# A change to a kernel

A Trainium2 kernel in raw Bass. Each change is traced through the code before it is run; then its result is given, and at the end why.

## The inputs

From the reference program:

~~~python
D_MODEL = 1024
BATCH = 1
SEQ = 512
DEPTH = 1
DEC_BATCH = 8
DEC_SEQ = 1
PAST_LEN = 4096
PAGE_SIZE = 128
H_A = 4
DK_A = 128
DV_A = 128
CONV_W = 4
H_B = 4
DK_B = 128
DV_B = 256
ROPE_BASE = 10000.0
CHUNK = 64
N_KEYS = 128
N_EXPERTS = N_KEYS * N_KEYS
PEER_HEADS = 8
PEER_DQ = 256
PEER_TOPK = 16
PEER_BLOCK = 128
EPS = 1e-6
QA = H_A * DK_A
VA = H_A * DV_A
QB = H_B * DK_B
VB = H_B * DV_B
CONV_CH = 2 * QA + VA
IN_SIZES = (CONV_CH, VA, H_A, H_A, QB, QB, VB, VB, D_MODEL, D_MODEL)
IN_DIM = CONV_CH + VA + 2 * H_A + 2 * QB + 2 * VB + 2 * D_MODEL
kernel_name = "hybrid_deltanet_retention_peer_step"
_drawn_inputs = setup_inputs
def setup_inputs(seed: int = 0) -> dict:
    key = jax.random.key(seed)
    ks = jax.random.split(key, 24)
    def nrm(k, shape, scale):
        return jax.random.normal(k, shape, jnp.float32) * scale
    dt = jnp.exp(jax.random.uniform(ks[9], (DEPTH, H_A), jnp.float32, math.log(1e-3), math.log(1e-1)))
    return {
        "x_prompt": nrm(ks[0], (BATCH, SEQ, D_MODEL), 1.0),
        "x_sample": nrm(ks[1], (DEC_BATCH, DEC_SEQ, D_MODEL), 1.0),
        "state_conv_a": nrm(ks[2], (DEPTH, DEC_BATCH, CONV_W - 1, CONV_CH), 1.0),
        "state_delta": nrm(ks[3], (DEPTH, DEC_BATCH, H_A, DK_A, DV_A), DK_A ** -0.5),
        "state_ret": nrm(ks[4], (DEPTH, DEC_BATCH, H_B, DK_B, DV_B), 0.5),
        "norm_mix": 1.0 + nrm(ks[5], (DEPTH, D_MODEL), 0.02),
        "w_in": nrm(ks[6], (DEPTH, D_MODEL, IN_DIM), D_MODEL ** -0.5),
        "conv_w": nrm(ks[7], (DEPTH, CONV_W, CONV_CH), CONV_W ** -0.5),
        "a_log": jnp.log(jax.random.uniform(ks[8], (DEPTH, H_A), jnp.float32, 1.0, 16.0)),
        "dt_bias": dt + jnp.log(-jnp.expm1(-dt)),
        "gn_a": 1.0 + nrm(ks[10], (DEPTH, DV_A), 0.02),
        "gn_b": 1.0 + nrm(ks[11], (DEPTH, DV_B), 0.02),
        "w_br_a": nrm(ks[12], (DEPTH, VA, D_MODEL), VA ** -0.5),
        "w_br_b": nrm(ks[13], (DEPTH, VB, D_MODEL), VB ** -0.5),
        "w_out": nrm(ks[14], (DEPTH, D_MODEL, D_MODEL), D_MODEL ** -0.5),
        "norm_ffn": 1.0 + nrm(ks[15], (DEPTH, D_MODEL), 0.02),
        "peer_wq": nrm(ks[16], (DEPTH, D_MODEL, PEER_HEADS * PEER_DQ), D_MODEL ** -0.5),
        "peer_keys": nrm(ks[17], (DEPTH, PEER_HEADS, 2, N_KEYS, PEER_DQ // 2), (PEER_DQ // 2) ** -0.5),
        "peer_u": nrm(ks[18], (DEPTH, N_EXPERTS, D_MODEL), D_MODEL ** -0.5),
        "peer_v": nrm(ks[19], (DEPTH, N_EXPERTS, D_MODEL), PEER_HEADS ** -0.5),
        "norm_final": 1.0 + nrm(ks[20], (D_MODEL,), 0.02),
    }
def setup_inputs(seed=0):
    import zlib
    import numpy as np
    out = dict(_drawn_inputs(seed))
    spreads = {}
    factors = {'gn_a': 30.494, 'gn_b': 33.738, 'norm_final': 25.67, 'norm_ffn': 13.162}
    for name, (base, spread) in spreads.items():
        noise = np.random.default_rng([zlib.crc32(name.encode()), seed]).standard_normal(out[name].shape)
        drawn = base * np.exp(spread * noise) if base else spread * noise
        out[name] = __import__('jax').numpy.asarray(drawn.astype(out[name].dtype))
    for name, factor in factors.items():
        out[name] = (out[name] * factor).astype(out[name].dtype)
    return out
~~~

## The kernel

This version passes the check below. Parts that the changes do not touch are left out, as marked.

~~~python
import numpy as np
from contextlib import ExitStack
import concourse.bass as bass
from concourse import mybir
F32 = mybir.dt.float32
F32R = mybir.dt.float32r
U32 = mybir.dt.uint32
ALU = mybir.AluOpType
ACT = mybir.ActivationFunctionType
AX = mybir.AxisListType
ds = bass.ds
P = 128
D = 1024
DC = D // P
NP_TOK = 512
NS = 8
T = NP_TOK + NS
HALF = T // 2
NT = 5
ROWS = [P, P, P, P, NS]
# ... lines 21 to 39 left out
NK = 128
PH = 8
TOPK = 16
GROUP = 32
STACK = 2 * GROUP + NS
HP = 2 * PH
WCOLS = 256
LEVELS = 7
HK = PH * TOPK
NE = NK * NK
PER_ROW = HK * NS // P
RING = 7
DEEP = 3
AHEAD = 5
BT = NP_TOK - P
WROW = D + BT
# ... lines 56 to 61 stand in the diff
COPIES = 64
COPY = NE // COPIES
COPY_FROM = {"proj_a": 0, "cv": 12, "dp": 18, "proj_b": 42, "branches": 53, "w_out": 57}
COPY_CHUNKS = {"proj_a": (2, 8), "proj_b": (4, 8), "branches": (4, 8)}
COPY_BEHIND = {"proj_a": 6, "proj_b": 7, "w_out": 7}
SIDE = 2 * H + 2 * DC
# ... lines 68 to 108 left out
def fence(eng, ins, sem, value):
    ins.then_inc(sem, 1)
    eng.wait_ge(sem, value)
class Own:
    def __init__(self, eng, sem):
        self.eng, self.sem, self.n = eng, sem, 0
    def fence(self, ins):
        self.n += 1
        fence(self.eng, ins, self.sem, self.n)
def begin(sp, loads, sem):
    for dst, src in loads:
        sp.dma_start(dst, src).then_inc(sem, 16)
def wait(eng, sem, value):
    if isinstance(value, int) and value <= 0:
        return
    eng.wait_ge(sem, value)
class Core:
    def __init__(self, nc, ctx):
        self.nc, self.ctx = nc, ctx
    def sb(self, name, shape, dt=F32, ctx=None, side=None):
        return (ctx or self.ctx).enter_context(self.nc.sbuf_tensor(name, shape, dt, side=side))
    def sem(self, name):
        self.sems.append(self.nc.alloc_semaphore(name=name))
        return self.sems[-1]
    def copy_values(self, sp, n):
        part = ds(n * COPY, COPY)
        sp.dma_start(self.value_rows[part, P:P + D], self.peer_uv[part, D:2 * D]).then_inc(self.values_copied, 16)
# ... lines 136 to 147 left out
def flat(t):
    return t[:, :, :].rearrange("p a b -> p (a b)")
@phase
def load_constants(k, a):
# ... lines 152 to 174 left out
    with nc.Block() as block:
        @block.sync
        def _(sp):
            sp.dma_start(k.square[:, :], a["c_square"]).then_inc(loaded, 16)
            sp.dma_start(vec_rows[0:DC, :], a["norm_mix"][0].rearrange("(c p) -> c p", p=P)).then_inc(loaded, 16)
            sp.dma_start(vec_rows[DC:2 * DC, :], a["norm_ffn"][0].rearrange("(c p) -> c p", p=P)).then_inc(loaded, 16)
            sp.dma_start(vec_rows[2 * DC:n_conv, :], a["conv_w"][0].rearrange("i (c p) -> (i c) p", p=P)).then_inc(loaded, 16)
            sp.dma_start(vec_rows[n_conv:n_conv + 1, :], a["gn_a"]).then_inc(loaded, 16)
            sp.dma_start(vec_rows[n_conv + 1:nvec, :], a["gn_b"][0].rearrange("(c p) -> c p", p=P)).then_inc(loaded, 16)
            sp.dma_start(k.a_neg[:, :], a["a_log"].to_broadcast([P, H])).then_inc(loaded, 16)
            sp.dma_start(k.dtb[:, :], a["dt_bias"].to_broadcast([P, H])).then_inc(loaded, 16)
# ... lines 186 to 202 left out
def first_norm(k, src, gain, hi, lo, load, extra):
    nc = k.nc
    with ExitStack() as ctx:
        sb = lambda n, s, dt=F32: k.sb("norm1_" + n, s, dt, ctx)
# ... lines 207 to 209 left out
        gain_loaded, stored, cleared, squared, rooted = (k.sem("norm1_" + n) for n in
            ("gain_loaded", "stored", "cleared", "squared", "rooted"))
        own_s, made, turned, hi_done, lo_done = (k.sem("norm1_" + n) for n in
# ... lines 213 to 215 left out
        with nc.Block() as block:
            @block.sync
            def _(sp):
                for t, r in enumerate(ROWS):
                    sp.dma_start(src[0:r, t, :], load[t]).then_inc(loaded[t], 16)
                    if t == 0:
                        sp.dma_start(gains_row[:, :], gain.to_broadcast([P, D])).then_inc(gain_loaded, 16)
# ... lines 223 to 226 left out
            def _(act):
# ... lines 228 to 233 left out
                def upper(t):
                    act.wait_ge(turned, t + 1)
                    act.activation(hi[:, :, tile(t)], x_ps(t), ACT.Copy).then_inc(hi_done, 1)
                act.wait_ge(cleared, 1)
# ... lines 238 to 243 left out
            def _(dve):
                own = Own(dve, own_s)
                def make(t):
# ... lines 247 to 249 left out
                    wait(dve, turned, t - 1)
                    dve.scalar_tensor_tensor(xn[0:r, t % 2, :], src[0:r, t, :], ms[0:r, t:t + 1], gains_row[0:r, :],
                                             ALU.mult, ALU.mult).then_inc(made, 1)
                def lower(t):
                    dve.wait_ge(hi_done, t + 1)
                    dve.tensor_tensor(lo[:, :, tile(t)], x_ps(t), hi[:, :, tile(t)].bitcast(F32),
                                      ALU.subtract).then_inc(lo_done, 1)
                dve.memset(ms[:, :], 0.0).then_inc(cleared, 1)
                dve.wait_ge(gain_loaded, 16)
# ... lines 259 to 280 left out
def stream(k, name, jobs, extra=(), first_raw=None, then=None, beside=(), follow_needs=(), late=()):
    nc = k.nc
    PARTS = 4
    with ExitStack() as ctx:
# ... lines 285 to 306 left out
        def chunks(eng, job, chunk0, go):
            first = int(chunk0 == 0)
# ... lines 309 to 315 left out
        with nc.Block() as block:
            @block.sync
            def _(sp):
                for job, chunk0, _r, _l in plan():
                    def load(i, b):
                        very_first = chunk0 == 0 and isinstance(i, int) and i == 0
                        if very_first and b == 0:
                            for n in range(PARTS if first_raw is None else 0):
                                sp.dma_start(raw[0][:, part(n), :], job.w[:, part(n), 0:WCOLS]).then_inc(w_first[n], 16)
                            return
                        sp.wait_ge(w_lo_done, chunk0 + 2 * i + b + 1)
                        sp.dma_start(raw[b][:, 0:job.kc, :],
                                     job.w[:, :, ds((2 * i + b) * WCOLS, WCOLS)]).then_inc(w_loaded[b], 16)
                        if very_first:
                            for n, ((dst, src), done) in enumerate(zip(extra, extra_done)):
                                if n not in late:
                                    sp.dma_start(dst, src).then_inc(done, 16)
                        elif copy_chunks[0] <= chunk0 + 2 * (0 if chunk0 else 1) and chunk0 < copy_chunks[1]:
                            k.copy_values(sp, copy_from + chunk0 - copy_chunks[0] + 2 * i + b)
# ... lines 335 to 347 left out
            def _(act):
# ... lines 349 to 352 left out
                gated = [job for job in jobs if job.gate is not None]
                def step(here, i, after):
                    job, chunk0, result0, least = here
                    for b in range(2):
                        for n in range(job.results):
# ... lines 358 to 363 left out
                            if job.gate is not None:
                                act.wait_ge(extra_done[gated.index(job)], 16)
# ... lines 366 to 368 left out
                            ps = k.pv[q % 2]
                            if job.turned:
                                act.activation(job.out(i, q), ps[:, :, 0:HALF], job.func).then_inc(taken, 1)
                            else:
                                act.activation(job.out(i, b, n), ps[0:ROWS[n], 0, 0:WCOLS], job.func).then_inc(taken, 1)
                plans = list(plan())
                for n in range(PARTS):
                    if first_raw is None:
                        act.wait_ge(w_first[n], 16)
                    act.activation(whi[0][:, part(n), :], raw[0][:, part(n), :], ACT.Copy).then_inc(first_hi, 1)
# ... lines 379 to 432 left out
            def _(pe):
                def products_of(job, chunk0, result0, i, b, n):
                    q = b * job.results + n
                    pe.wait_ge(taken, result0 - FREE_W + 2 * job.results * i + q + 1)
                    ps = k.pv[q % 2]
# ... lines 438 to 454 left out
                for job, chunk0, result0, least in plan():
                    first = int(chunk0 == 0)
# ... lines 457 to 467 left out
def mm3(pe, out, kc, left, lhi, llo, right, rhi, rlo, before=None):
    for c in range(kc):
        if before is not None:
            before(c)
        pe.matmul(out, left(llo, c), right(rhi, c), start=(c == 0), stop=False)
        pe.matmul(out, left(lhi, c), right(rlo, c), start=False, stop=False)
        ins = pe.matmul(out, left(lhi, c), right(rhi, c), start=False, stop=(c == kc - 1))
    return ins
class Side:
    def __init__(self, k, name, ctx):
        before = sum(list(SIDE_BESIDE.values())[:list(SIDE_BESIDE).index(name)])
# ... lines 479 to 483 left out
        sb = lambda n, s, dt=F32: [k.sb(f"{name}_{n}{b}", s, dt, ctx) for b in two]
        if not self.halves:
            return
        self.raw, self.w_hi, self.w_lo = sb("w_raw", [P, DC, P]), sb("w_hi", [P, DC, P], F32R), sb("w_lo", [P, DC, P], F32R)
        self.result = sb("result", [P, 1, T])
# ... lines 489 to 491 left out
    def load(self, sp, n):
        if n < len(self.tiles):
            wait(sp, self.split, n - 1)
            sp.dma_start(self.raw[n % 2][:, :, :],
                         columns(self.w, side_column(self.tiles[n]), P)).then_inc(self.loaded[n % 2], 16)
    def on_sync(self, sp, other_loads=None):
# ... lines 498 to 501 left out
        for n, tile in enumerate(self.tiles):
# ... lines 503 to 507 left out
            sp.dma_start(self.dram[:, tile:tile + 1, :], self.result[n % 2][:, :, :]).then_inc(self.stored[n % 2], 16)
        for b in range(2 if self.halves else 0):
            wait(sp, self.stored[b], 16 * ((len(self.tiles) + 1 - b) // 2))
    def on_gpsimd(self, pool):
        for n in range(len(self.tiles)):
            pool.wait_ge(self.rounded, n + 1)
            pool.tensor_tensor(self.w_lo[n % 2][:, :, :], self.raw[n % 2][:, :, :],
                               self.w_hi[n % 2][:, :, :].bitcast(F32), ALU.subtract).then_inc(self.split, 1)
    def quarters(self, pe, count):
        for _ in range(min(count, 2 * self.halves - self.quarter)):
# ... lines 518 to 521 left out
            if part == 0:
                pe.wait_ge(self.split, n + 1)
                wait(pe, self.taken, q - 1)
# ... lines 525 to 531 left out
    def round(self, act, n):
        if n < len(self.tiles):
            act.wait_ge(self.loaded[n % 2], 16 * (n // 2 + 1))
            wait(act, self.products, 2 * n - 2)
            act.activation(self.w_hi[n % 2][:, :, :], self.raw[n % 2][:, :, :], ACT.Copy).then_inc(self.rounded, 1)
    def on_scalar(self, act, first=0, last=None, open_=True):
# ... lines 538 to 542 left out
    def take(self, act, q):
        n, h = divmod(q, 2)
        act.wait_ge(self.products, q + 1)
        if h == 1:
            self.round(act, n + 2)
        wait(act, self.stored[n % 2], 16 * (n // 2))
        act.activation(self.result[n % 2][:, 0, h * HALF:(h + 1) * HALF], self.k.pb[6 + h][:, 0:HALF],
                       ACT.Copy).then_inc(self.taken, 1)
def side_column(tile):
    return COL_QK_B + tile * P if tile < 2 * H else COL_SEL_A + (tile - 2 * H) * P
def first_chunk(w, c0):
# ... lines 554 to 562 stand in the diff
        scores[TOPK * u + 8] = u + 1
        retrieve |= {TOPK * u + j: (u + 1, n) for n, j in enumerate((9, 11, 13, 15))}
        weight[TOPK * u + 17], normalise[TOPK * u + 18] = u + 1, u + 1
    scores |= {112: sample, 122: PH, 133: PH + 1}
    retrieve |= {b: (sample, n) for n, b in enumerate((113, 115, 117, 119))}
    retrieve |= {b: (PH, n) for n, b in enumerate((123, 125, 127, 129))}
    retrieve |= {b: (PH + 1, n) for n, b in enumerate((134, 136, 138, 140))}
    weight |= {121: sample, 131: PH, 142: PH + 1}
    normalise |= {122: sample, 132: PH}
    return retrieve, scores, weight, normalise
def columns(w, c0, n):
    return w.rearrange("(c p) n -> p c n", p=P)[:, :, c0:c0 + n]
# ... lines 575 to 581 left out
def small_projection(k, pre, hi, lo, beta, logd, early):
    nc = k.nc
    n = 2 * H
    with ExitStack() as ctx:
# ... lines 586 to 596 left out
        with nc.Block() as block:
            @block.sync
            def _(sp):
                side.on_sync(sp, lambda: begin(sp, early, early_loaded))
                wait(sp, early_loaded, 16 * len(early))
# ... lines 602 to 655 left out
def convolve(k, a, o, pre, k_tok, v_tok, st):
# ... lines 657 to 659 left out
    with ExitStack() as ctx:
# ... lines 661 to 677 left out
        with nc.Block() as block:
# ... lines 679 to 728 left out
            def _(dve):
# ... lines 730 to 759 left out
                for n in range(2 * H):
                    dve.wait_ge(spread, n + 1)
                    dve.scalar_tensor_tensor(pre[:, n, 0:T], pre[:, n, 0:T], DK ** -0.5 if n < H else 1.0,
                                             flat(k.pv[1 + n % 2])[:, 0:T], ALU.mult, ALU.mult).then_inc(normed, 1)
# ... lines 764 to 793 left out
def delta_solve(k, pre, k_tok, v_tok, beta, logd, masks, kept):
# ... lines 795 to 797 left out
    with ExitStack() as ctx:
        LT, X, XT, QK, kbg, gC = kept
        B = k.sb("B", [P, 2, H, P], F32, ctx)
# ... lines 801 to 810 left out
        b_done, y_mm, y_done, z_mm, x_done, scaled, kd_done = (k.sem("dp_" + n) for n in
# ... lines 812 to 985 left out
class StateUpdate:
# ... lines 987 to 993 left out
    def on_scalar(self, act, b):
        if b < NS:
            wait(act, self.outer, self.units * (b - 1))
            act.activation(self.key_of[0:STACK, b % 2, :], self.keys[0:STACK, :], ACT.Copy,
                           scale=self.k.whose8[0:STACK, b:b + 1]).then_inc(self.masked, 1)
# ... lines 999 to 1026 left out
        self.cleared, self.upper = k.sem(name + "_cleared"), k.sem(name + "_upper")
# ... lines 1028 to 1037 left out
def delta_finish(k, a, o, pre, k_tok, v_tok, beta, logd, gate, kept, hi, lo, early):
# ... lines 1039 to 1041 left out
    with ExitStack() as ctx:
        sb = lambda n, shape, dt=F32: k.sb("df_" + n, shape, dt, ctx)
# ... lines 1044 to 1051 left out
        sem = lambda n: k.sem("df_" + n)
# ... lines 1053 to 1055 left out
        own_s, e_done, kq_cleared, ready_q, ready_g, small, small_taken, states_mm, q_copied, dv_done, sample_out = (sem(n) for n in
            ("own", "e_done", "kq_cleared", "ready_q", "ready_g", "small", "small_taken", "states_mm", "q_copied", "dv_done",
             "sample_out"))
        early_loaded, cleared, squared, rooted, ready, turned, hi_done, lo_done, stacked = (sem(n) for n in
# ... lines 1060 to 1071 left out
        with nc.Block() as block:
# ... lines 1073 to 1165 left out
            def _(dve):
# ... lines 1167 to 1189 left out
                def scale(t):
# ... lines 1191 to 1198 left out
                def lower(t):
                    r = ROWS[t]
                    dve.wait_ge(hi_done, t + 1)
                    dve.scalar_tensor_tensor(lo[:, :, t * P:t * P + r], bank(turn_bank(t))[:, :, 0:r], k.gn_a,
                                             hi[:, :, t * P:t * P + r].bitcast(F32), ALU.mult, ALU.subtract).then_inc(lo_done, 1)
# ... lines 1204 to 1243 left out
            def _(act):
# ... lines 1245 to 1259 left out
                def upper(t):
                    r = ROWS[t]
                    act.wait_ge(turned, t + 1)
                    act.activation(hi[:, :, t * P:t * P + r], bank(turn_bank(t))[:, :, 0:r], ACT.Copy,
                                   scale=k.gn_a).then_inc(hi_done, 1)
# ... lines 1265 to 1303 left out
def retention(k, a, o, qk_b, v_b, kb_tok, S_sample, key_rows, value_rows, gate, hi, lo, early):
# ... lines 1305 to 1307 left out
    with ExitStack() as ctx:
# ... lines 1309 to 1322 left out
        qk_mm, a_done, own_s, os_mm, s_done, o_done, stored = (k.sem("rp_" + n) for n in
# ... lines 1324 to 1326 left out
        early_loaded, squared, rooted, ready, turned, hi_done, lo_done, cleared = (k.sem("gate_b_" + n) for n in
# ... lines 1328 to 1335 left out
        with nc.Block() as block:
# ... lines 1337 to 1349 left out
            def _(pe):
                def scores(t):
                    wait(pe, a_done, t)
# ... lines 1353 to 1356 left out
                def turn(j):
                    t, r = ORDER[j], ROWS[ORDER[j]]
                    pe.wait_ge(ready, j + 1)
                    for c in range(2):
                        wait(pe, lo_done, 2 * (j - 1) + c + 1)
# ... lines 1362 to 1410 left out
            def _(dve):
# ... lines 1412 to 1420 left out
                def scale(j):
# ... lines 1422 to 1429 left out
                def lower(j):
                    t, r = ORDER[j], ROWS[ORDER[j]]
                    for c in range(2):
                        dve.wait_ge(hi_done, 2 * j + c + 1)
                        dve.scalar_tensor_tensor(lo[:, c:DC:2, t * P:t * P + r], turn_ps(c, r), k.gn_b[:, c:c + 1],
                                                 hi[:, c:DC:2, t * P:t * P + r].bitcast(F32),
                                                 ALU.mult, ALU.subtract).then_inc(lo_done, 1)
# ... lines 1437 to 1441 left out
                dve.memset(ss[:, :, :], 0.0).then_inc(cleared, 1)
# ... lines 1443 to 1483 left out
            def _(act):
# ... lines 1485 to 1491 left out
                def upper(j):
                    t, r = ORDER[j], ROWS[ORDER[j]]
                    for c in range(2):
                        act.wait_ge(turned, 2 * j + c + 1)
                        act.activation(hi[:, c:DC:2, t * P:t * P + r], turn_ps(c, r), ACT.Copy,
                                       scale=k.gn_b[:, c:c + 1]).then_inc(hi_done, 1)
# ... lines 1498 to 1503 left out
                act.wait_ge(cleared, 1)
# ... lines 1505 to 1536 left out
def experts(k, a, o, x_hi, x_lo, x_first, h_store, again, q, keys, keysT, h_tok, gains_row, h_out, uv_row):
    nc = k.nc
    TILES = NT - 1
    UNITS = TILES * PH
    SAMPLE = UNITS
    SLOTS = TILES * HK + PER_ROW
    PAIRS = HK + PER_ROW
    LAST = TILES - 1
    order = [*range(HK), *range(HK * TILES, SLOTS), *range(HK, HK * TILES)]
    tiles = [0, TILES, *range(1, TILES)]
    ends = [p + 1 for p, n in enumerate(order) if p + 1 == SLOTS or order[p + 1] // HK != n // HK]
# ... lines 1548 to 1557 stand in the diff
    with ExitStack() as ctx:
        sb = lambda n, s, dt=F32: k.sb("ex_" + n, s, dt, ctx)
        w_raw = [sb(f"w_raw{b}", [P, DC, P]) for b in range(DEEP)]
        w_hi, w_lo = ([sb(f"{n}{b}", [P, DC, P], F32R) for b in range(DEEP)] for n in ("w_hi", "w_lo"))
        z_rows = sb("z_rows", [P, DEEP, BT])
        q_s = sb("q_s", [P, HP, PH * NS])
        spread = q_s[:, :, :].rearrange("p a b -> p (a b)")[:, 0:SPREADS * P].rearrange("p (n c) -> p n c", c=P)
        rest = sb("rest", [P, 2, NK])
        top, top_f, top_i = sb("top", [P, 2, TOPK]), sb("top_f", [P, 2, TOPK]), sb("top_i", [P, 2, TOPK], U32)
        cand, hot = sb("cand", [P, TOPK, TOPK]), sb("hot", [P, 2, TOPK, TOPK])
        sel, pick = sb("sel", [P, TOPK], U32), sb("pick", [P, 2, TOPK], U32)
        res = sb("res", [P, 2, TOPK])
        best = sb("best", [P, UNITS + 1, TOPK])
        gate = k.ret[:, SLOTS:SLOTS + (UNITS + 1) * TOPK].rearrange("p (u k) -> p u k", k=TOPK)
# ... lines 1572 to 1578 stand in the diff
        x_of = lambda t: x_first if t == 0 else x_rest[:, t - 1, :]
        v_rows = flat(uv_row)
        sem = lambda n: k.sem("ex_" + n)
# ... lines 1582 to 1589 stand in the diff
        h_loaded, stored = several("h_loaded", 2), several("stored", 2)
        summed, squared, rooted, ready = (sem(n) for n in ("summed", "squared", "rooted", "ready"))
        gain_loaded, x_out, x_in, sample_out, sample_in = (sem(n) for n in
            ("gain_loaded", "x_out", "x_in", "sample_out", "sample_in"))
        h_stored, norm_cleared, norm_squared, norm_rooted, x_made = (sem(n) for n in
            ("h_stored", "norm_cleared", "norm_squared", "norm_rooted", "x_made"))
        keys_turned, keys_done, x_turned, hi_done, lo_done = (sem(n) for n in
            ("keys_turned", "keys_done", "x_turned", "hi_done", "lo_done"))
# ... lines 1598 to 1604 stand in the diff
        def gate_of(n):
            return gate[:, n // TOPK, n % TOPK:n % TOPK + 1] if n < TILES * HK else gate_s[:, n % HK:n % HK + 1]
        def by_dve(i):
            return i not in (2, 3, 4)
        def lowered(eng, i):
            if by_dve(i):
                eng.wait_ge(split_v, sum(by_dve(m) for m in range(i + 1)))
# ... lines 1612 to 1622 stand in the diff
            eng.tensor_tensor(w_lo[b][:, :, :], w_raw[b][:, :, :], w_hi[b][:, :, :].bitcast(F32),
                              ALU.subtract).then_inc(split_v if by_dve(i) else split_p, 1)
        def row_used(eng, p):
            if p in by_vector:
                eng.wait_ge(vector_done, on_vector[p + 1])
            else:
                eng.wait_ge(v_done, on_tensor[p + 1])
        def value_at(b):
            first = PAIRS % RING * 2 * D
# ... lines 1632 to 1640 left out
        with nc.Block() as block:
            @block.sync
            def _(sp):
                def fetch(j):
                    t, r = tiles[j], ROWS[tiles[j]]
                    wait(sp, stored[j % 2], 16 * (j // 2))
                    sp.dma_start(fin[0:r, j % 2, :], h_store[t * P:t * P + r, :]).then_inc(h_loaded[j % 2], 16)
                def result(j):
                    t = tiles[j]
                    out = o["y_p"][0, t * P:(t + 1) * P, :] if t < TILES else o["y_s"][:, 0, :]
                    sp.wait_ge(ready, j + 1)
                    sp.dma_start(out, fin[0:ROWS[t], j % 2, :]).then_inc(stored[j % 2], 16)
# ... lines 1653 to 1662 stand in the diff
                    to = k.value_rows[b * P:(b + 1) * P, :]
                    sp.dma_start(to[:, 0:P], z_rows[:, b % DEEP, 0:P]).then_inc(z_stored[b % DEEP], 16)
                    sp.dma_start(to[:, P + D:WROW], z_rows[:, b % DEEP, P:BT]).then_inc(z_stored[b % DEEP], 16)
                load(0)
                load(1)
                for dst, src in h_out:
                    sp.dma_start(dst, src).then_inc(h_stored, 16)
                load(2)
                sp.wait_ge(h_stored, 32)
# ... lines 1672 to 1679 stand in the diff
                        sp.wait_ge(x_made, NT)
                        sp.dma_start(again["x"], x_of(TILES)[0:NS, :]).then_inc(x_out, 16)
                        sp.wait_ge(x_out, 16)
                    if i == 124:
                        sp.wait_ge(gated, place[SAMPLE] + 1)
                        sp.wait_ge(idx_ready, place[SAMPLE] + 1)
                        for name, x in (("eidx", eidx), ("gate", gate)):
                            per_head = again[name].rearrange("(b h j) c -> h b (j c)", b=NS, h=PH)
                            for h in range(PH):
                                sp.dma_start(per_head[h], x[h * NS:(h + 1) * NS, SAMPLE, :]).then_inc(sample_out, 16)
                    if i == 126:
                        sp.wait_ge(sample_out, 16 * 2 * PH)
                        sp.dma_start(eidx_s[:, :], again["eidx"]).then_inc(sample_in, 16)
                        sp.dma_start(gate_s[:, :], again["gate"]).then_inc(sample_in, 16)
                    if i == 12:
                        each = P // NS
# ... lines 1696 to 1706 stand in the diff
            @block.gpsimd
            def _(pool):
                def gather_pair(p):
                    n = order[p]
                    u = n // TOPK
                    if n % TOPK == 0 and u < SAMPLE:
                        pool.wait_ge(idx_ready, place[u] + 1)
                    if n % TOPK == 0 and u == SAMPLE:
                        pool.wait_ge(sample_in, 32)
                    if p == 0:
                        pool.wait_ge(keys_turned, HP // 4)
# ... lines 1718 to 1725 left out
                def gather_value(p):
                    n = order[p]
                    u = n // TOPK
                    if n % TOPK == 0:
                        pool.wait_ge(idx_ready, place[u] + 1)
# ... lines 1731 to 1738 left out
                    pool.indirect_dma_start(value_slot(p)[0], None, k.value_rows,
                                            bass.IndirectOffsetOnAxis(ap=eidx[:, u, n % TOPK:n % TOPK + 1], axis=0),
                                            element_offset=0 if n // HK == 1 else P).then_inc(value_loaded[b], 16)
# ... lines 1742 to 1745 left out
                for p in range(AHEAD, PAIRS):
                    gather_pair(p)
                pool.wait_ge(k.values_copied, 16 * COPIES)
                for b in range(DEEP):
                    pool.wait_ge(z_stored[b], 32 * len(range(b, NE // P, DEEP)))
                for p in range(PAIRS, SLOTS):
# ... lines 1752 to 1768 stand in the diff
                    wait(pe, s_free, j - 1)
                    for p in range(2):
                        out = score_bank(j)[0:r, p * NK:(p + 1) * NK]
                        if u == 0:
# ... lines 1773 to 1783 stand in the diff
                    ins.then_inc(s_mm, 1)
                def add_row(p):
                    t = order[p] // HK
                    r, j = ROWS[t], tiles.index(t)
                    begins = ends[j - 1]
                    first = all(m in by_vector for m in range(begins, p))
                    last = all(m in by_vector for m in range(p + 1, ends[j]))
                    if first and j >= 2:
# ... lines 1792 to 1811 left out
                def turn_tile(t):
                    r = ROWS[t]
                    pe.wait_ge(x_made, t + 1)
                    wait(pe, lo_done, t - 1)
# ... lines 1816 to 1826 left out
                for n in range(2):
                    lowered(pe, n)
                    ins = mm3(pe, k.pb[4][:, n * P:(n + 1) * P], DC, lambda x, c: x[:, c, :], w_hi[n], w_lo[n],
                              lambda x, c: x[:, c, 0:P], x_hi, x_lo)
                ins.then_inc(first_q, 1)
                turn_tile(2)
                pe.wait_ge(keys_done, HP // 4)
                scores(0)
                turn_tile(3)
# ... lines 1836 to 1854 stand in the diff
                        scores(u + 3)
            @block.scalar
            def _(act):
                def upper(i):
                    b = i % DEEP
                    act.wait_ge(w_loaded[b], 16 * (i // DEEP + 1))
# ... lines 1861 to 1873 stand in the diff
                    act.activation(z_rows[:, b % DEEP, :], k.pb[b % 2][:, 0:BT], ACT.Gelu).then_inc(z_made, 1)
                def weight(u):
                    r = rows(u)
                    act.wait_ge(idx_ready, place[u] + 1)
                    act.activation(gate[0:r, u, :], best[0:r, u, :], ACT.Exp, bias=shift[0:r, u:u + 1],
                                   accum_out=tot[0:r, u:u + 1]).then_inc(expd, 1)
                def row(p):
                    n = order[p]
                    c = coef[:, n:n + 1]
                    act.wait_ge(dotted, p + 1)
                    fence(act, act.activation(c, c, ACT.Gelu), weighed, 2 * p + 1)
                    if n < HK:
                        act.wait_ge(gated, place[n // TOPK] + 1)
                    else:
                        act.wait_ge(sample_in, 32)
                    fence(act, act.activation(c, c, ACT.Copy, scale=gate_of(n)), weighed, 2 * p + 2)
                    if n >= HK:
                        wait(act, v_done, on_tensor[p] - SPREADS + 1)
                        act.activation(spread[:, on_tensor[p] % SPREADS, 0:NS], k.whose, ACT.Copy,
                                       scale=c).then_inc(spread_done, 1)
# ... lines 1894 to 1900 stand in the diff
                    r = ROWS[t]
                    fence(act, act.activation(squares[0:r, :], h_tok[0:r, t, :], ACT.Square, scale=D ** -0.5,
                                              accum_out=norm_ms[0:r, t:t + 1]), norm_squared, t + 1)
                    act.activation(norm_ms[0:r, t:t + 1], norm_ms[0:r, t:t + 1], ACT.Sqrt,
                                   bias=k.eps[0:r, :]).then_inc(norm_rooted, 1)
                def keys_out(g):
                    act.wait_ge(keys_turned, g + 1)
                    act.activation(keysT[:, 4 * g:4 * g + 4, :].rearrange("p a b -> p (a b)"), k.pb[4 + g],
                                   ACT.Copy).then_inc(keys_done, 1)
                def upper_x(t):
                    act.wait_ge(x_turned, t + 1)
                    act.activation(x_hi[:, :, tile(t)], x_ps(t), ACT.Copy).then_inc(hi_done, 1)
# ... lines 1913 to 1927 left out
                act.activation(q[:, 0:2, 0:P], k.pb[4][:, 0:2 * P].rearrange("p (n t) -> p n t", n=2),
                               ACT.Copy).then_inc(first_taken, 1)
                upper_x(2)
                upper(2)
                upper_x(3)
                upper_x(4)
                act.wait_ge(cleared, 1)
                for i, (kind, n) in enumerate(blocks):
# ... lines 1936 to 1956 stand in the diff
                        root(add_at[p - 1])
                act.activation(unused[:, :], k.eps[:, :], ACT.Sqrt)
                root(NT - 1)
            @block.vector
            def _(dve):
                own = Own(dve, own_s)
                two = range(2)
                eights = (slice(0, 8), slice(8, 16))
                def scored(u):
                    return score_bank(place[u])[0:rows(u), :].rearrange("p (n c) -> p n c", n=2)
                def axes_first(u):
                    r, ps = rows(u), scored(u)
                    dve.wait_ge(s_mm, place[u] + 1)
# ... lines 1970 to 2013 left out
                def dot(p):
# ... lines 2015 to 2020 left out
                    dve.tensor_tensor_reduce(u, u, x, 1.0, 0.0, ALU.mult, ALU.add, coef[:, n:n + 1]).then_inc(dotted, 1)
                def add_vector(p):
# ... lines 2023 to 2025 left out
                    wait(dve, vector_done, on_vector[p])
# ... lines 2027 to 2033 left out
                def picked(p):
                    n, m = order[p], p - PAIRS
                    z = value_slot(p)[2]
                    dve.wait_ge(gated, place[n // TOPK] + 1)
# ... lines 2038 to 2040 left out
                    else:
                        wait(dve, v_done, on_tensor[p] - SPREADS + 1)
                        dve.scalar_tensor_tensor(spread[:, on_tensor[p] % SPREADS, :], z, gate_of(n), k.eye,
                                                 ALU.mult, ALU.mult).then_inc(diagonal, 1)
                def normalise(u):
                    r = rows(u)
                    dve.wait_ge(expd, place[u] + 1)
                    own.fence(dve.reciprocal(tot[0:r, u:u + 1], tot[0:r, u:u + 1]))
                    dve.tensor_scalar(gate[0:r, u, :], gate[0:r, u, :], tot[0:r, u:u + 1], None, ALU.mult).then_inc(gated, 1)
                def add(j):
                    r = ROWS[tiles[j]]
                    last = ends[j] - (VECTOR_LAST if j == NT - 1 else 0)
                    wait(dve, vector_done, on_vector[last])
# ... lines 2054 to 2060 left out
                    if j == NT - 1:
# ... lines 2062 to 2064 left out
                        dve.wait_ge(vector_done, on_vector[SLOTS])
# ... lines 2066 to 2068 left out
                def scale(j):
                    t, r = tiles[j], ROWS[tiles[j]]
                    dve.wait_ge(gain_loaded, 16)
# ... lines 2072 to 2088 left out
                dve.memset(q_s[:, :, :], 0.0).then_inc(cleared, 1)
                make_x(0)
                make_x(1)
                lower(dve, 0)
                lower_x(0)
                lower(dve, 1)
                make_x(2)
                lower_x(1)
                make_x(3)
                make_x(4)
                lower_x(2)
# ... lines 2100 to 2110 stand in the diff
                    if p == HK:
                        add(0)
                    if i in retrieve_at:
# ... lines 2114 to 2125 stand in the diff
                    if i in PARTS_AT and u + 2 < UNITS:
                        retrieve(u + 2, PARTS_AT.index(i))
                    if i == 15 and u + 2 < UNITS:
# ... lines 2129 to 2131 left out
                    if p - 4 in add_at:
                        scale(add_at[p - 4])
                add(NT - 1)
                scale(NT - 1)
def program(nc, a, o, h_store, side_dram, again, value_rows):
    w_in = a["w_in"][0]
    with ExitStack() as whole:
        k = Core(nc, whole)
        k.pv = [whole.enter_context(nc.psum_tensor(f"ps{n}", [P, 2, 512], F32)) for n in range(4)]
        k.pb = [k.pv[n // 2][:, n % 2, :] for n in range(8)]
        norm2 = ExitStack()
        load_constants(k, a)
        x_hi, x_lo = k.sb("x_hi", [P, DC, T], F32R), k.sb("x_lo", [P, DC, T], F32R)
# ... lines 2145 to 2147 left out
        with ExitStack() as c:
            x_tok = k.sb("x_tok", [P, NT, D], F32, c)
            first_norm(k, x_tok, a["norm_mix"], x_hi, x_lo,
                          load=[a["x_prompt"][0, t * P:(t + 1) * P, :] for t in range(4)] + [a["x_sample"][:, 0, :]],
# ... lines 2152 to 2219 left out
        x_first = k.sb("x_first", [P, D])
# ... lines 2221 to 2254 left out
~~~

## The check

Each version is built for the chip and then run in the instruction-level simulator with its race detector on. The run must end, and the outputs must be finite and agree with the reference within bounds. A version can fail by a data race, a semaphore race, a deadlock, NaN or inf, wrong values, a read of memory that it has not written, or a refusal by the build. The simulator fills memory that was never written with NaN and refuses most reads of bytes that still belong to an earlier tile.

## Change 1, to the kernel above

~~~diff
--- before.py
+++ after.py
@@ -56,6 +56,8 @@
 VALUE_SLOT = D + 2 * P
 VALUES = 10
 ROWS_FROM = 8
+FULL = 3
+QUERY_ROWS = [5 + 9 * n for n in range(2 * (PH - FULL) - 2)]
 SPREADS = 6
 PARTS_AT = (1, 4, 7, 10)
 VECTOR_LAST = 1
@@ -554,9 +556,10 @@
     return columns(w, c0, WCOLS)
 def expert_blocks():
     out, z = [("q", 0), ("q", 1)], iter(range(NE // P))
-    for u in range(PH - 1):
-        out += [("q", 2 * (u + 1) + j // 3) if j in (0, 3) else ("z", next(z)) for j in range(TOPK)]
-    return out + [("z", n) for n in z]
+    for u in range(1, PH):
+        kind = "q" if u < FULL else "first"
+        out += [(kind, 2 * u + j // 3) if j in (0, 3) else ("z", next(z)) for j in range(TOPK)]
+    return out + [("z", n) for n in z], [("rest", n) for n in range(2 * FULL, HP)]
 def unit_schedule(sample):
     retrieve, scores, weight, normalise = {}, {}, {1: 0}, {2: 0}
     for u in range(PH - 1):
@@ -1548,10 +1551,14 @@
     add_at = {ends[j] + 3: j for j in range(1, NT - 1)}
     turns = [*range(PH), SAMPLE, *range(PH, UNITS)]
     place = {x: j for j, x in enumerate(turns)}
-    blocks = expert_blocks()
+    blocks, later = expert_blocks()
+    B = len(blocks)
+    all_blocks = blocks + later
+    query_at = {PAIRS + m: B + 2 + n for n, m in enumerate(QUERY_ROWS)}
     rests = {HK + PER_ROW + 4 * m + 3 for m in range((SLOTS - PAIRS) // 4)}
     late = {PAIRS + m for m in range(12)} | {ends[3] + m for m in range(12)}
-    by_vector = {*range(HK), *(rests - late), *range(SLOTS - VECTOR_LAST, SLOTS)}
+    more = {PAIRS + m for m in range(12, QUERY_ROWS[-1] + 9) if m % TOPK in (5, 13)}
+    by_vector = {*range(HK), *(rests - late), *more, *range(SLOTS - VECTOR_LAST, SLOTS)}
     rows_upto = lambda p, kind: sum((m in by_vector) == kind for m in range(p))
     on_tensor, on_vector = ([rows_upto(p, kind) for p in range(SLOTS + 1)] for kind in (False, True))
     retrieve_at, scores_at, weight_at, normalise_at = unit_schedule(SAMPLE)
@@ -1572,7 +1579,7 @@
         shift, tot = sb("shift", [P, UNITS + 1]), sb("tot", [P, UNITS + 1])
         eidx = sb("eidx", [P, UNITS + 1, TOPK], U32)
         eidx_s, gate_s = sb("eidx_s", [P, PER_ROW], U32), sb("gate_s", [P, PER_ROW])
-        x_rep, gain = sb("x_rep", [P, D])[:, :], w_raw[1][:, :, :].rearrange("p c n -> p (c n)")
+        x_rep, gain = [sb("x_rep", [P, D])[:, :]] * 2
         coef = k.ret[:, 0:SLOTS]
         fin, ms, unused = sb("fin", [P, 2, D]), sb("ms", [P, NT]), sb("unused", [P, 1])
         x_rest = flat(q)[:, 4 * D:8 * D].rearrange("p (t d) -> p t d", d=D)
@@ -1582,8 +1589,8 @@
         several = lambda n, count: [k.sem(f"ex_{n}{b}") for b in range(count)]
         w_loaded, z_stored = several("w_loaded", DEEP), several("z_stored", DEEP)
         rounded, split_v, split_p, z_mm, z_made = (sem(n) for n in ("rounded", "split_v", "split_p", "z_mm", "z_made"))
-        q_mm, q_done, s_mm, s_free, own_s, idx_ready, expd, cleared, gated = (sem(n) for n in
-            ("q_mm", "q_done", "s_mm", "s_free", "own", "idx_ready", "expd", "cleared", "gated"))
+        q_mm, q_done, rest_mm, rest_done, s_mm, s_free, own_s, idx_ready, expd, cleared, gated = (sem(n) for n in
+            ("q_mm", "q_done", "rest_mm", "rest_done", "s_mm", "s_free", "own", "idx_ready", "expd", "cleared", "gated"))
         pair_loaded, value_loaded = several("pair_loaded", RING), several("value_loaded", VALUES)
         dotted, weighed, spread_done, diagonal, v_done, vector_done = (sem(n) for n in
             ("dotted", "weighed", "spread_done", "diagonal", "v_done", "vector_done"))
@@ -1598,7 +1605,8 @@
         first_q, first_taken = sem("first_q"), sem("first_taken")
         k.sems.append(k.values_copied)
         norm_ms, squares = sb("norm_ms", [P, NT]), uv_row[:, 3, 0:D]
-        tile = lambda t: slice(t * P, t * P + ROWS[t])
+        at_column = lambda t: t * P + (NS if 0 < t < TILES else 0) if t < TILES else P
+        tile = lambda t: slice(at_column(t), at_column(t) + ROWS[t])
         x_ps = lambda t: k.pv[t % 2].rearrange("p b (c t) -> p (b c) t", t=P)[:, :, 0:ROWS[t]]
         def rows(u):
             return P if u < SAMPLE else PH * NS
@@ -1612,11 +1620,13 @@
             else:
                 eng.wait_ge(split_p, sum(not by_dve(m) for m in range(i + 1)))
         def multiplied(eng, i):
-            kind, n = blocks[i]
+            kind, n = all_blocks[i]
             if kind == "z":
                 eng.wait_ge(z_mm, n + 1)
+            elif kind == "first":
+                eng.wait_ge(q_mm, n + 1)
             else:
-                eng.wait_ge(q_mm, 2 * n + 2)
+                eng.wait_ge(rest_mm, n + 1)
         def lower(eng, i):
             eng.wait_ge(rounded, i + 1)
             b = i % DEEP
@@ -1653,10 +1663,10 @@
                     if j + 2 < NT:
                         fetch(j + 2)
                 def load(i):
-                    kind, n = blocks[i]
+                    kind, n = all_blocks[i]
                     if i >= DEEP:
                         lowered(sp, i - DEEP)
-                    src = columns(a["peer_wq"][0], n * P, P) if kind == "q" else a["peer_ut"][n]
+                    src = a["peer_ut"][n] if kind == "z" else columns(a["peer_wq"][0], n * P, P)
                     sp.dma_start(w_raw[i % DEEP][:, :, :], src).then_inc(w_loaded[i % DEEP], 16)
                 def store(b):
                     sp.wait_ge(z_made, b + 1)
@@ -1672,8 +1682,7 @@
                 fetch(0)
                 fetch(1)
                 for i, (kind, n) in enumerate(blocks):
-                    if i + DEEP < len(blocks):
-                        load(i + DEEP)
+                    load(i + DEEP)
                     if i and blocks[i - 1][0] == "z":
                         store(blocks[i - 1][1])
                     if i == 8:
@@ -1696,11 +1705,14 @@
                         for b in range(NS):
                             sp.dma_start(x_rep[b * each:(b + 1) * each, :],
                                          again["x"][b:b + 1, :].to_broadcast([each, D])).then_inc(x_in, 16)
-                    if i == len(blocks) - 1:
-                        lowered(sp, len(blocks) - 2)
-                        sp.dma_start(gain, a["norm_final"].unsqueeze(0).to_broadcast([P, D])).then_inc(gain_loaded, 16)
                 store(blocks[-1][1])
-                for j in range(NT):
+                sp.wait_ge(dotted, PAIRS)
+                sp.dma_start(gain, a["norm_final"].unsqueeze(0).to_broadcast([P, D])).then_inc(gain_loaded, 16)
+                result(0)
+                result(1)
+                for i in range(B + DEEP, len(all_blocks)):
+                    load(i)
+                for j in range(2, NT):
                     result(j)
                 sp.wait_ge(stored[0], 16 * 3)
                 sp.wait_ge(stored[1], 16 * 2)
@@ -1752,17 +1764,21 @@
                     gather_value(p)
             @block.tensor
             def _(pe):
-                def queries(i, n):
+                def queries(i, kind, n):
                     lowered(pe, i)
-                    for h in range(2):
-                        wait(pe, q_done, 2 * n + h - 1)
-                        mm3(pe, k.pb[4 + h][:, 0:HALF], DC, lambda x, c: x[:, c, :], w_hi[i % DEEP], w_lo[i % DEEP],
-                            lambda x, c: x[:, c, h * HALF:(h + 1) * HALF], x_hi, x_lo).then_inc(q_mm, 1)
+                    if kind != "rest":
+                        wait(pe, q_done, n)
+                        mm3(pe, k.pb[4][:, 0:P + NS], DC, lambda x, c: x[:, c, :], w_hi[i % DEEP], w_lo[i % DEEP],
+                            lambda x, c: x[:, c, 0:P + NS], x_hi, x_lo).then_inc(q_mm, 1)
+                    if kind != "first":
+                        wait(pe, rest_done, n)
+                        mm3(pe, k.pb[5][:, 0:BT], DC, lambda x, c: x[:, c, :], w_hi[i % DEEP], w_lo[i % DEEP],
+                            lambda x, c: x[:, c, P + NS:T], x_hi, x_lo).then_inc(rest_mm, 1)
                 def activities(i, b):
                     lowered(pe, i)
                     wait(pe, z_made, b - 1)
                     mm3(pe, k.pb[b % 2][:, 0:BT], DC, lambda x, c: x[:, c, :], w_hi[i % DEEP], w_lo[i % DEEP],
-                        lambda x, c: x[:, c, P:NP_TOK], x_hi, x_lo).then_inc(z_mm, 1)
+                        lambda x, c: x[:, c, P + NS:T], x_hi, x_lo).then_inc(z_mm, 1)
                 def scores(u):
                     j, r = place[u], rows(u)
                     t, h = divmod(u, PH)
@@ -1773,11 +1789,11 @@
                             pe.wait_ge(first_taken, 1)
                         if u < SAMPLE:
                             if u:
-                                pe.wait_ge(q_done, 4 * h + 4)
+                                pe.wait_ge(q_done if t == 0 else rest_done, 2 * h + 2)
                             ins = pe.matmul(out, q[:, 2 * h + p, t * P:(t + 1) * P], keysT[:, 2 * h + p, :],
                                             start=True, stop=True)
                         else:
-                            pe.wait_ge(q_done, 2 * HP)
+                            pe.wait_ge(q_done, HP)
                             for h in range(PH):
                                 ins = pe.matmul(out, q_s[:, 2 * h + p, :], keysT[:, 2 * h + p, :],
                                                 start=(h == 0), stop=(h == PH - 1))
@@ -1836,19 +1852,23 @@
                 turn_tile(4)
                 pe.wait_ge(lo_done, NT)
                 for i, (kind, n) in enumerate(blocks):
-                    if kind == "q":
-                        queries(i, n)
+                    if kind == "z":
+                        activities(i, n)
                     else:
-                        activities(i, n)
+                        queries(i, kind, n)
                     if i in scores_at:
                         scores(scores_at[i])
                     if HK <= i - ROWS_FROM - 1 < PAIRS:
                         add_row(i - ROWS_FROM - 1)
-                for p in range(len(blocks) - ROWS_FROM - 1, PAIRS):
+                for p in range(B - ROWS_FROM - 1, PAIRS):
                     add_row(p)
                 scores(PH + 2)
+                for n, (kind, block) in enumerate(later[0:2]):
+                    queries(B + n, kind, block)
                 for p in range(PAIRS, SLOTS):
                     u, i = divmod(order[p], TOPK)
+                    if p in query_at:
+                        queries(query_at[p], *all_blocks[query_at[p]])
                     if p not in by_vector:
                         add_row(p)
                     if i == TOPK - 2 and u + 3 < UNITS:
@@ -1861,13 +1881,14 @@
                     if i >= DEEP:
                         multiplied(act, i - DEEP)
                     act.activation(w_hi[b][:, :, :], w_raw[b][:, :, :], ACT.Copy).then_inc(rounded, 1)
-                def take(n, h):
-                    act.wait_ge(q_mm, 2 * n + h + 1)
-                    ps = k.pb[4 + h]
-                    if h:
-                        act.activation(q_s[:, n, n // 2 * NS:(n // 2 + 1) * NS], ps[:, HALF - NS:HALF], ACT.Copy)
-                    end = min((h + 1) * HALF, NP_TOK)
-                    act.activation(q[:, n, h * HALF:end], ps[:, 0:end - h * HALF], ACT.Copy).then_inc(q_done, 1)
+                def take(kind, n):
+                    if kind != "rest":
+                        act.wait_ge(q_mm, n + 1)
+                        act.activation(q_s[:, n, n // 2 * NS:(n // 2 + 1) * NS], k.pb[4][:, P:P + NS], ACT.Copy)
+                        act.activation(q[:, n, 0:P], k.pb[4][:, 0:P], ACT.Copy).then_inc(q_done, 1)
+                    if kind != "first":
+                        act.wait_ge(rest_mm, n + 1)
+                        act.activation(q[:, n, P:NP_TOK], k.pb[5][:, 0:BT], ACT.Copy).then_inc(rest_done, 1)
                 def activate(b):
                     act.wait_ge(z_mm, b + 1)
                     wait(act, z_stored[b % DEEP], 32 * (b // DEEP))
@@ -1894,7 +1915,7 @@
                 def root(j):
                     t, r = tiles[j], ROWS[tiles[j]]
                     act.wait_ge(summed, j + 1)
-                    fence(act, act.activation(flat(k.pv[2])[0:r, :], fin[0:r, j % 2, :], ACT.Square, scale=D ** -0.5,
+                    fence(act, act.activation(x_first[0:r, :], fin[0:r, j % 2, :], ACT.Square, scale=D ** -0.5,
                                               accum_out=ms[0:r, t:t + 1]), squared, j + 1)
                     act.activation(ms[0:r, t:t + 1], ms[0:r, t:t + 1], ACT.Sqrt, bias=k.eps[0:r, :]).then_inc(rooted, 1)
                 def square(t):
@@ -1936,21 +1957,26 @@
                     if i and blocks[i - 1][0] == "z":
                         activate(blocks[i - 1][1])
                     elif i:
-                        take(blocks[i - 1][1], 0)
-                        take(blocks[i - 1][1], 1)
-                    if i and i + 2 < len(blocks):
+                        take(*blocks[i - 1])
+                    if i:
                         upper(i + 2)
                     if 0 <= i - ROWS_FROM < PAIRS:
                         row(i - ROWS_FROM)
                     if i in weight_at:
                         weight(weight_at[i])
                 activate(NE // P - 1)
-                for p in range(len(blocks) - ROWS_FROM, PAIRS):
+                for p in range(B - ROWS_FROM, PAIRS):
                     row(p)
                 root(0)
+                take(*later[0])
                 root(1)
+                take(*later[1])
                 for p in range(PAIRS, SLOTS):
                     u, i = divmod(order[p], TOPK)
+                    if p + 6 in query_at:
+                        upper(query_at[p + 6])
+                    if p - 2 in query_at:
+                        take(*all_blocks[query_at[p - 2]])
                     if i == 13 and u + 2 < UNITS:
                         weight(u + 2)
                     if p - 1 in add_at and add_at[p - 1] > 1:
@@ -2100,11 +2126,11 @@
                 lower_x(3)
                 lower_x(4)
                 retrieve(0)
-                for i in range(len(blocks)):
+                for i in range(B):
                     p = i - ROWS_FROM
                     if 0 <= p < PAIRS:
                         dot(p)
-                    if 5 <= i + 2 < len(blocks) and by_dve(i + 2):
+                    if i + 2 >= 5:
                         lower(dve, i + 2)
                     if 0 < p <= HK:
                         add_vector(p - 1)
@@ -2114,12 +2140,14 @@
                         retrieve(*retrieve_at[i])
                     if i in normalise_at:
                         normalise(normalise_at[i])
-                for p in range(len(blocks) - ROWS_FROM, PAIRS):
+                for p in range(B - ROWS_FROM, PAIRS):
                     dot(p)
                 scale(0)
                 normalise(PH + 1)
                 for p in range(PAIRS, SLOTS):
                     u, i = divmod(order[p], TOPK)
+                    if p + 4 in query_at:
+                        lower(dve, query_at[p + 4])
                     picked(p)
                     if p - 1 in by_vector and p - 1 >= PAIRS:
                         add_vector(p - 1)
~~~

### Trace

1. Hunks in order.
- Constants: FULL=3, QUERY_ROWS.
- `expert_blocks` gives kinds q/first/z plus a second list `later`.
- `blocks, later`, B, `all_blocks`, `query_at`, `more` in `by_vector`.
- `gain` aliases `x_rep`.
- New semaphores rest_mm and rest_done.
- `tile` moves the sample columns of x_hi/x_lo to 128:136.
- `multiplied` has three cases.
- SP: `load` runs past B, the gain load moves behind `dotted`, later loads follow the results.
- PE: `queries` splits into bank 4 (0:136) and bank 5 (0:392); `activities` reads columns 136:520; score waits change; later queries are added.
- Act: `take` is split, `root` uses x_first as scratch, uppers and takes are added to the slot loop.
- DVE: lowers are added.

2. Sizes. NE//P = 128 z blocks. `out` starts with 2, then 7 groups of 16 (14 z each, so 98 z), then 30 z: B = 2+112+30 = 144. q has n=0..5 and first has n=6..15. `later` is rest n=6..15, 10 entries, at indices 144..153. PER_ROW = 8, PAIRS = 136, SLOTS = 520. QUERY_ROWS = 5,14,23,32,41,50,59,68, so query_at = {141:146, 150:147, 159:148, ..., 204:153}. The count of 8 agrees with 154-146.

3. Column layout. Tile 0 is 0:128, the sample tile is 128:136, tile 1 is 136:264 and tile 3 is 392:520. The first product reads 0:P, `activities` reads 136:520 (BT=384). `take` puts 128:136 into q_s and bank 5's 0:384 into q[:, n, 128:512]. All are consistent. The fp32 outputs are 136 and 384 wide; each fits one 2 KiB bank.

4. Does bank 4 or 5 get overwritten unread? `wait(pe, q_done, n)` before writing block n closes bank 4: q_done counts one per block, n=0..15. Bank 5 has `wait(pe, rest_done, n)`; n=6 needs 6, which the q blocks supplied. Block 0 is preceded by `keys_done` and, inside scores(0), by `first_taken`. These lines hold.

5. Is the q_s copy without an increment covered? In `take` it precedes the q copy that carries `q_done`, on strictly FIFO ScalarE. The sample score waits for q_done 16, i.e. the increment of the last q copy. For the final q_s write, the following q copy is its successor in that queue, as it was before. Nothing printed here makes this fail first.

6. Gain over x_rep: could a sample dot still read it? SP waits `dotted` >= 136, all pair dots, before the DMA. Closed. x_first as scratch in `root`: tile 0 dots read it; act has waited `dotted` to 136 through row(135) before root(0). The two roots are separated by `fence`. Closed too.

7. Weight loads. SP at i=143 calls load(146), needing lowered(143). After results 0 and 1 it loads 147 after lowered(144), 148 after lowered(145), and 149 after lowered(146).

8. DVE lowers in the block loop: `if i + 2 >= 5` with i up to 143 gives 5..145. Pool has 2,3,4 by `by_dve`; DVE 0 and 1 come earlier. So 0..145 are lowered, and 144 and 145 serve `later[0:2]`. In the slot loop `if p + 4 in query_at` gives first p=137, 137+4=141, hence lower(146), which does `eng.wait_ge(rounded, 147)`.

9. Act rounds. `upper(2)` is printed before the loop, with 0 and 1 in the omitted prelude; the loop's `if i: upper(i + 2)` starts at upper(3) and ends at i=143 with upper(145). `rounded` is then 146. Could the omitted prelude hold an extra round? The first loop call is upper(3) in both versions, and `lower` waits exactly i+1, so 0,1,2 is the prelude that the passing numbering needs; it cannot contain block 146.

10. Who rounds block 146? The slot loop is `for p in range(PAIRS, SLOTS)` with `if p + 6 in query_at`. The key for 146 is 141, which needs p=135. The loop begins at p=136, testing 142: absent. p=137..143 test 143..149: absent. At p=144, 144+6=150 is a key, giving upper(147). So upper(146) is never issued. The straight-line part between the loops is root(0), take(later[0]), root(1), take(later[1]); no upper there.

11. Can upper(147) stand in by raising `rounded` to 147? It sits at act's p=144. Before it, at p=143, `if p - 2 in query_at` holds (141), so act runs take('rest', 8), which does `act.wait_ge(rest_mm, 9)`.

12. rest_mm count. q blocks 0..5 give 6. PE's `for n, (kind, block) in enumerate(later[0:2])` gives 7 and 8; their waits rest_done 6 and 7 are met by take(*later[0]) on act. The ninth increment is PE's queries(146) at p=141. That call begins with `lowered(pe, 146)`, needing a split_v count that only DVE's lower(146) supplies.

13. Cycle: act at p=143 waits for rest_mm 9; PE at p=141 waits for split_v of block 146; DVE at p=137 waits for rounded 147; that increment is act's at p=144, behind its own wait. No other engine increments `rounded`. SP also stops at load(149). Even if act, PE or DVE stop earlier on gathers or gates fed by DVE, nothing supplies the missing round.

14. Anything before that point? `multiplied` in upper(144) and upper(145) asks for z blocks 141 and 142, both in PE's loop. scores(10), i.e. t=1, h=2, wait for rest_done 6: supplied. scores(8) and scores(9) need 2 and 4: supplied. scores(11) needs 8, given by the two takes. `more` only moves rows from 136 on between PE and DVE; the `on_tensor` and `on_vector` tables are derived from the same set. The gain load changes order, not its increment of 16. score_bank and the accumulator banks are in omitted lines, so their relation to bank 5 in the slot phase cannot be judged.

15. Weighing. The missing upper(146) is certain on every schedule and stops the second phase at its first later query. Possible bank sharing remains unseen and ranks below. The forecast is a deadlock among act, PE and DVE near slots 137 to 143.

Verdict before the run: it deadlocks (chance of passing: 3 in 100).

### Result

The version deadlocked.

~~~text
DeadlockException: Deadlock detected!
simulate(): machine quiescent with 19 timeline(s) still parked — deadlock:
  Core 0: DVE waits for ACT, ACT waits for DVE.
  The program has branches, so an instruction said to be still to come may never run.
  Core 0: DVE is stuck at I-19992 (TensorTensor, kernel.py:1633): ex_rounded (Sem107) is 146 and must be >= 147. ACT I-18310 (Activation, kernel.py:1883) would add 1, but comes 5 instructions after I-18301, where ACT is stuck; 6 more instructions would add to it.
  Core 0: ACT is stuc
~~~

## Trying a fix

Step 10 found this fault: DVE needs ex_rounded (Sem107) 147 for block 146 but has 146, and ACT's I-18310 is likely upper(147). ACT's line is cut. The missing upper(146) must precede root(1), whose sum likely comes after DVE's slot 137.

~~~diff
--- before.py
+++ after.py
@@ -1966,4 +1966,5 @@
                         weight(weight_at[i])
                 activate(NE // P - 1)
+                upper(B + 2)
                 for p in range(B - ROWS_FROM, PAIRS):
                     row(p)
~~~

Block 146 is loaded by SP at i=143, and upper(146) waits for z_mm 128, which activate(127) has already awaited. Rounds then run 0 to 153 in order, so lower(146) gets 147 and every later take has its product. No space is added. The remaining risk is a second fault that the deadlock hid, chiefly bank 5 against the left-out score and accumulator banks in the slot phase. That leaves a pass likely. Chance of passing: 72 in 100.

The patched version passed the check.

The run confirms that one early `upper(B + 2)` closes the stop and that no second fault shows in the simulator; the patched version was not run on a chip. It cures the fault and keeps all eight later query blocks at their slots. The "must precede root(1)" rests on the left-out call of `add(1)`. A start of `QUERY_ROWS` so late that ACT's `upper(146)` falls in its slot loop and DVE's `lower(146)` comes after `add(1)` is another place to mend.

## Why change 1 failed

The rule comes from the code and the message: a wait needs an increment that its own waiter does not hold back. Before the change, every weight block from 3 on was rounded by the block loop's `upper(i + 2)`, and blocks 0 to 2 before that loop, so no slot offset mattered. A chip would wait for ever too; the hang page of the Trainium skill names unsatisfiable semaphore waits as a cause.

The trace in hindsight. The forecast was right; step 10 decided it, with steps 8 and 9.
Step 1, "bank 5 (0:392)": the output is `k.pb[5][:, 0:BT]` with BT = 384, so it is 0:384, as step 3 has it.
Step 12, "rest_done 6 and 7 are met by take(*later[0])": 6 comes from the q blocks 0 to 5, and only 7 from that take.
Step 13, "act at p=143 waits for rest_mm 9": ACT likely stops earlier, at `root(1)`, so the cycle is ACT with DVE, as the message says.
Step 13, "PE at p=141 waits for split_v of block 146": slot 137 is not in `by_vector`, and its `diagonal` increment comes from `picked(137)`, behind DVE's stuck `lower`, so PE likely stops in `add_row(137)` (its waits are not printed).
Step 13, "SP also stops at load(149)": `result(1)` needs `ready` 2, likely from `scale(1)` at DVE's p=143, so SP likely stops before load(147).
Step 14 rested its bank doubt on left-out lines. The patched version keeps those banks and passed, which settles it for the simulator only.

To carry over. When work is scheduled at fixed offsets before a key slot, check for each engine that the first key minus its largest offset still lies inside its loop, or that the work which falls before the loop is issued ahead of it, and that the new wait does not precede an increment which the supplier needs first.
